# Attention value product: transposes issued one key tile ahead of the accumulation; one more triangular-inverse block assigned to GpSimd

A Trainium2 kernel in Tile, reviewed for correctness before it was run.

## The reference

~~~python
import jax, jax.numpy as jnp
from jax import lax
import numpy as np
D_MODEL = 1024
BATCH = 1
SEQ = 256
DEPTH = 1
DEC_BATCH = 1
DEC_SEQ = 2048
PAST_LEN = 128
GRID_W = 64
HEAD_DIM = 64
RWKV_WIDTH = D_MODEL // 2
RWKV_HEADS = RWKV_WIDTH // HEAD_DIM
ATT_WIDTH = D_MODEL - RWKV_WIDTH
ATT_Q_HEADS = ATT_WIDTH // HEAD_DIM
ATT_KV_HEADS = 2
ATT_GROUP = ATT_Q_HEADS // ATT_KV_HEADS
KV_WIDTH = ATT_KV_HEADS * HEAD_DIM
W_LORA = 64
A_LORA = 64
G_LORA = 128
D_FF = -(-8 * D_MODEL // (3 * 256)) * 256
Q_BLOCK = 128
ROPE_THETA = 10000.0
ROPE_PAIRS = HEAD_DIM // 4
NORM_EPS = 1e-6
LNX_EPS = 64e-5
RWKV_SPLIT = [RWKV_WIDTH, RWKV_WIDTH, RWKV_WIDTH, W_LORA, W_LORA, A_LORA, A_LORA, G_LORA]
RWKV_COLS = int(sum(RWKV_SPLIT))
ATT_SPLIT = [ATT_WIDTH, KV_WIDTH, KV_WIDTH]
IN_COLS = RWKV_COLS + int(sum(ATT_SPLIT))
RWKV_SPLIT_IDX = [int(i) for i in np.cumsum(RWKV_SPLIT)[:-1]]
ATT_SPLIT_IDX = [int(i) for i in np.cumsum(ATT_SPLIT)[:-1]]
kernel_name = 'hybrid_rwkv7_axial_gqa_encoder'
def rms_norm(x, g):
    xf = x.astype(jnp.float32)
    y = xf * lax.rsqrt(jnp.mean(xf * xf, axis=-1, keepdims=True) + NORM_EPS)
    return (y * g.astype(jnp.float32)).astype(x.dtype)
def centred_shift(z, mu_prev, mu_next):
    z_prev = jnp.pad(z[:, :-1], ((0, 0), (1, 0), (0, 0)))
    z_next = jnp.pad(z[:, 1:], ((0, 0), (0, 1), (0, 0)))
    return z + mu_prev * (z_prev - z) + mu_next * (z_next - z)
def wkv7_scan(r, decay, k, v, a_vec, b_vec, reverse):
    B, T, H, N = r.shape
    xs = tuple(jnp.swapaxes(t, 0, 1) for t in (r, decay, k, v, a_vec, b_vec))
    def step(S, inp):
        r_t, w_t, k_t, v_t, a_t, b_t = inp
        sa = jnp.einsum('bhvk,bhk->bhv', S, a_t)
        S = S * w_t[:, :, None, :] + sa[..., None] * b_t[:, :, None, :] + v_t[..., None] * k_t[:, :, None, :]
        return S, jnp.einsum('bhvk,bhk->bhv', S, r_t)
    S0 = jnp.zeros((B, H, N, N), jnp.float32)
    _, ys = lax.scan(step, S0, xs, reverse=reverse)
    return jnp.swapaxes(ys, 0, 1)
def rwkv7_mix(z, mu_prev, mu_next, k_k, k_a, r_k, w0_f, w_lora_f, w0_b, w_lora_b,
              a0_f, a_lora_f, a0_b, a_lora_b, g_lora, lnx_w, lnx_b):
    B, T, _ = z.shape
    f32 = jnp.float32
    zf = centred_shift(z.astype(f32), mu_prev.astype(f32), mu_next.astype(f32))
    r, k, v, wd_f, wd_b, ad_f, ad_b, gd = jnp.split(zf, RWKV_SPLIT_IDX, axis=-1)
    def heads(t):
        return t.reshape(B, T, RWKV_HEADS, HEAD_DIM)
    kk = heads(k * k_k.astype(f32))
    kk = kk * lax.rsqrt(jnp.maximum(jnp.sum(kk * kk, axis=-1, keepdims=True), 1e-12))
    r_h, v_h = heads(r), heads(v)
    def direction(wd, w0, w_lora, ad, a0, a_lora, reverse):
        w_log = -jax.nn.softplus(-(w0.astype(f32) + jnp.tanh(wd) @ w_lora.astype(f32))) - 0.5
        decay = heads(jnp.exp(-jnp.exp(w_log)))
        a = jax.nn.sigmoid(a0.astype(f32) + ad @ a_lora.astype(f32))
        kd = heads(k * (1.0 + (a - 1.0) * k_a.astype(f32)))
        y = wkv7_scan(r_h, decay, kd, v_h, -kk, kk * heads(a), reverse)
        return y, kd
    y_f, kd_f = direction(wd_f, w0_f, w_lora_f, ad_f, a0_f, a_lora_f, False)
    y_b, kd_b = direction(wd_b, w0_b, w_lora_b, ad_b, a0_b, a_lora_b, True)
    y = y_f + y_b
    mu = jnp.mean(y, axis=-1, keepdims=True)
    var = jnp.mean(jnp.square(y - mu), axis=-1, keepdims=True)
    yn = ((y - mu) * lax.rsqrt(var + LNX_EPS)).reshape(B, T, RWKV_WIDTH)
    yn = yn * lnx_w.astype(f32) + lnx_b.astype(f32)
    kb = 0.5 * (kd_f + kd_b)
    bonus = (jnp.sum(r_h * kb * r_k.astype(f32), axis=-1, keepdims=True) * v_h).reshape(B, T, RWKV_WIDTH)
    g = jax.nn.sigmoid(gd) @ g_lora.astype(f32)
    return ((yn + bonus) * g).astype(z.dtype)
def axial_angles(T):
    n_rows = T // GRID_W
    row = jnp.broadcast_to(jnp.arange(n_rows, dtype=jnp.float32)[:, None], (n_rows, GRID_W)).reshape(-1)
    col = jnp.broadcast_to(jnp.arange(GRID_W, dtype=jnp.float32)[None, :], (n_rows, GRID_W)).reshape(-1)
    inv = ROPE_THETA ** (-jnp.arange(ROPE_PAIRS, dtype=jnp.float32) / ROPE_PAIRS)
    return row[:, None] * inv, col[:, None] * inv
def rope_half(x, ang):
    c = jnp.cos(ang)[None, :, None, :].astype(x.dtype)
    s = jnp.sin(ang)[None, :, None, :].astype(x.dtype)
    x1, x2 = x[..., :ROPE_PAIRS], x[..., ROPE_PAIRS:]
    return jnp.concatenate([x1 * c - x2 * s, x1 * s + x2 * c], axis=-1)
def axial_rope(x, ang_row, ang_col):
    h = HEAD_DIM // 2
    return jnp.concatenate([rope_half(x[..., :h], ang_row), rope_half(x[..., h:], ang_col)], axis=-1)
def axial_gqa(z, q_gain, k_gain):
    B, T, _ = z.shape
    q, k, v = jnp.split(z, ATT_SPLIT_IDX, axis=-1)
    q = q.reshape(B, T, ATT_Q_HEADS, HEAD_DIM)
    k = k.reshape(B, T, ATT_KV_HEADS, HEAD_DIM)
    v = v.reshape(B, T, ATT_KV_HEADS, HEAD_DIM)
    ang_row, ang_col = axial_angles(T)
    q = axial_rope(rms_norm(q, q_gain), ang_row, ang_col)
    k = axial_rope(rms_norm(k, k_gain), ang_row, ang_col)
    nb = T // Q_BLOCK
    qb = q.reshape(B, nb, Q_BLOCK, ATT_KV_HEADS, ATT_GROUP, HEAD_DIM).transpose(1, 0, 2, 3, 4, 5)
    scale = HEAD_DIM ** -0.5
    def block(q_blk):
        s = jnp.einsum('bqhgd,bkhd->bhgqk', q_blk, k).astype(jnp.float32) * scale
        p = jax.nn.softmax(s, axis=-1).astype(v.dtype)
        return jnp.einsum('bhgqk,bkhd->bqhgd', p, v)
    o = lax.map(block, qb)
    return o.transpose(1, 0, 2, 3, 4, 5).reshape(B, T, ATT_WIDTH)
def encoder_layer(x, norm1_g, w_in, mu_prev, mu_next, k_k, k_a, r_k, w0_f, w_lora_f, w0_b, w_lora_b,
                  a0_f, a_lora_f, a0_b, a_lora_b, g_lora, lnx_w, lnx_b, q_gain, k_gain, w_out,
                  norm2_g, ffn_gate, ffn_up, ffn_down):
    h = rms_norm(x, norm1_g)
    z = h @ w_in
    y_rwkv = rwkv7_mix(z[..., :RWKV_COLS], mu_prev, mu_next, k_k, k_a, r_k, w0_f, w_lora_f, w0_b,
                       w_lora_b, a0_f, a_lora_f, a0_b, a_lora_b, g_lora, lnx_w, lnx_b)
    y_att = axial_gqa(z[..., RWKV_COLS:], q_gain, k_gain)
    x = x + jnp.concatenate([y_rwkv, y_att], axis=-1) @ w_out
    h = rms_norm(x, norm2_g)
    x = x + (jax.nn.silu(h @ ffn_gate) * (h @ ffn_up)) @ ffn_down
    return x
def trunk(x, layer_params, norm_f_g):
    for l in range(DEPTH):
        x = encoder_layer(x, *[p[l] for p in layer_params])
    return rms_norm(x, norm_f_g)
def setup_inputs(seed: int = 0) -> dict:
    key = jax.random.key(seed)
    ks = jax.random.split(key, 32)
    L, D, RW, H, N = DEPTH, D_MODEL, RWKV_WIDTH, RWKV_HEADS, HEAD_DIM
    nrm = jax.random.normal
    f32 = jnp.float32
    return {
        'x_prompt': nrm(ks[0], (BATCH, SEQ, D), f32),
        'x_sample': nrm(ks[1], (DEC_BATCH, DEC_SEQ, D), f32),
        'norm1_g': 1.0 + 0.02 * nrm(ks[2], (L, D), f32),
        'w_in': nrm(ks[3], (L, D, IN_COLS), f32) * D ** -0.5,
        'mu_prev': jax.random.uniform(ks[4], (L, RWKV_COLS), f32, 0.0, 0.4),
        'mu_next': jax.random.uniform(ks[5], (L, RWKV_COLS), f32, 0.0, 0.4),
        'k_k': 0.85 + 0.05 * nrm(ks[6], (L, RW), f32),
        'k_a': 1.0 + 0.05 * nrm(ks[7], (L, RW), f32),
        'r_k': 0.1 * nrm(ks[8], (L, H, N), f32),
        'w0_f': jax.random.uniform(ks[9], (L, RW), f32, -6.0, 1.0),
        'w_lora_f': 0.1 * nrm(ks[10], (L, W_LORA, RW), f32) * W_LORA ** -0.5,
        'w0_b': jax.random.uniform(ks[11], (L, RW), f32, -6.0, 1.0),
        'w_lora_b': 0.1 * nrm(ks[12], (L, W_LORA, RW), f32) * W_LORA ** -0.5,
        'a0_f': 0.1 * nrm(ks[13], (L, RW), f32),
        'a_lora_f': 0.1 * nrm(ks[14], (L, A_LORA, RW), f32) * A_LORA ** -0.5,
        'a0_b': 0.1 * nrm(ks[15], (L, RW), f32),
        'a_lora_b': 0.1 * nrm(ks[16], (L, A_LORA, RW), f32) * A_LORA ** -0.5,
        'g_lora': nrm(ks[17], (L, G_LORA, RW), f32) * G_LORA ** -0.5,
        'lnx_w': 1.0 + 0.02 * nrm(ks[18], (L, RW), f32),
        'lnx_b': 0.01 * nrm(ks[19], (L, RW), f32),
        'q_gain': 1.0 + 0.02 * nrm(ks[20], (L, HEAD_DIM), f32),
        'k_gain': 1.0 + 0.02 * nrm(ks[21], (L, HEAD_DIM), f32),
        'w_out': nrm(ks[22], (L, D, D), f32) * D ** -0.5,
        'norm2_g': 1.0 + 0.02 * nrm(ks[23], (L, D), f32),
        'ffn_gate': nrm(ks[24], (L, D, D_FF), f32) * D ** -0.5,
        'ffn_up': nrm(ks[25], (L, D, D_FF), f32) * D ** -0.5,
        'ffn_down': nrm(ks[26], (L, D_FF, D), f32) * D_FF ** -0.5,
        'norm_f_g': 1.0 + 0.02 * nrm(ks[27], (D,), f32),
    }
def reference(x_prompt, x_sample, norm1_g, w_in, mu_prev, mu_next, k_k, k_a, r_k, w0_f, w_lora_f,
              w0_b, w_lora_b, a0_f, a_lora_f, a0_b, a_lora_b, g_lora, lnx_w, lnx_b, q_gain, k_gain,
              w_out, norm2_g, ffn_gate, ffn_up, ffn_down, norm_f_g):
    layer_params = (norm1_g, w_in, mu_prev, mu_next, k_k, k_a, r_k, w0_f, w_lora_f, w0_b, w_lora_b,
                    a0_f, a_lora_f, a0_b, a_lora_b, g_lora, lnx_w, lnx_b, q_gain, k_gain, w_out,
                    norm2_g, ffn_gate, ffn_up, ffn_down)
    y_prompt = trunk(x_prompt, layer_params, norm_f_g)
    y_sample = trunk(x_sample, layer_params, norm_f_g)
    return (y_prompt, y_sample)
_drawn_inputs = setup_inputs
def setup_inputs(seed=0):
    import zlib
    import numpy as np
    out = dict(_drawn_inputs(seed))
    spreads = {}
    factors = {'norm1_g': 3.772,
     'w_lora_f': 8.0,
     'w_lora_b': 8.0,
     'a0_f': 5.224,
     'a_lora_f': 6.369,
     'a0_b': 5.217,
     'a_lora_b': 5.939,
     'lnx_w': 8.0,
     'lnx_b': 8.0,
     'q_gain': 8.0,
     'k_gain': 8.0,
     'norm2_g': 4.141,
     'norm_f_g': 3.116}
    for name, (base, spread) in spreads.items():
        noise = np.random.default_rng([zlib.crc32(name.encode()), seed]).standard_normal(out[name].shape)
        drawn = base * np.exp(spread * noise) if base else spread * noise
        out[name] = __import__('jax').numpy.asarray(drawn.astype(out[name].dtype))
    for name, factor in factors.items():
        out[name] = (out[name] * factor).astype(out[name].dtype)
    return out
~~~

## The kernel before

This version passed the check below.

Parts that the change does not touch are left out, as marked.

~~~python
from contextlib import ExitStack
import numpy as np
import concourse.bass as bass
from concourse import mybir
F32 = mybir.dt.float32
F32R = mybir.dt.float32r
BF16 = mybir.dt.bfloat16
AF = mybir.ActivationFunctionType
ALU = mybir.AluOpType
AX = mybir.AxisListType
PSUM = bass.MemoryType.PSUM
DRAM = bass.MemoryType.DRAM
P = 128
T = 2304
TP = 256
D = 1024
KD = D // P
NRW = 15
RWC = NRW * P
ATT = 768
FF = 2816
NFF = FF // P
C = 64
NCH = T // C
CDEC = float(np.exp(-0.5))
KBLOCKS = [(0, 256)] + [(256 + 512 * i, 256 + 512 * (i + 1)) for i in range(4)]
P1_CHUNKS = (2, 2, 2)
BLOCKS = [(0, 256, 2, 0), (256, 640, 0, 0), (640, 1152, 1, 0), (1152, 1408, 2, 4), (1408, 1920, 3, 0), (1920, 2304, 4, 0)]
RW_READY = ((0, 1), (2, 3), (4, 5))
CT_ORDER = (12, 13, 14, 4, 0, 8, 15, 16, 17, 18, 19, 20, 5, 1, 9, 6, 2, 10, 7, 3, 11)
NGROUP = 5
E_STEPS = 5
N_EARLY = 2
INV_POOL = ((3, 0), (1, 1), (4, 0), (2, 1))
FF_ORDER = (1, 0, 2)
ATT_ORDER = (6, 7, 8, 9, 10, 11, 0, 1, 2, 3, 4, 5, 12, 13, 14, 15, 16, 17)
RATE_E, RATE_S = 1.0, 2.75
PB, XB, W_BUFS = 23, 2, 4
ZW = T + 4
def zcol(t):
    return t + 1 if t < TP else t + 3
PV = {}
_o = 0
for _n, _w in (("mu_prev", 15), ("mu_next", 15), ("k_k", 4), ("k_a", 4), ("r_k", 4), ("w0_f", 4), ("w0_b", 4),
               ("a0_f", 4), ("a0_b", 4), ("lnx_w", 4), ("lnx_b", 4)):
    PV[_n] = (_o, _o + _w)
    _o += _w
NPV = _o
CONST_COLS = {}
_o = 0
for _n, _w in (("ident", 128), ("gmask_f", 128), ("gmask_b", 128), ("reset", 512), ("bd32", 128), ("bd64", 128),
               ("hsel", 2)):
    CONST_COLS[_n] = (_o, _o + _w)
    _o += _w
NCONST = _o
def const_arrays():
    c = np.zeros((P, NCONST), np.float32)
    def put(n, a):
        lo, hi = CONST_COLS[n]
        c[:, lo:hi] = a
    i = np.arange(P)
    put("ident", np.eye(P))
    s, t = (i % 64)[:, None], (i % 64)[None, :]
    second = i[None, :] >= 64
    put("gmask_f", np.where(second, s <= t, s < t))
    put("gmask_b", np.where(second, s >= t, s > t))
    put("reset", np.broadcast_to(np.arange(512) % C != 0, (P, 512)))
    put("bd32", (i // 32)[:, None] == (i // 32)[None, :])
    put("bd64", (i // 64)[:, None] == (i // 64)[None, :])
    put("hsel", (i // 64)[:, None] == np.arange(2)[None, :])
    tok = np.arange(2048)
    inv = 10000.0 ** (-np.arange(16, dtype=np.float32) / 16)
    row = ((tok // 64).astype(np.float32)[:, None] * inv.astype(np.float32)).astype(np.float32)
    col = ((tok % 64).astype(np.float32)[:, None] * inv.astype(np.float32)).astype(np.float32)
    cos = np.concatenate([np.cos(row), np.cos(row), np.cos(col), np.cos(col)], 1)
    sin = np.concatenate([-np.sin(row), np.sin(row), -np.sin(col), np.sin(col)], 1)
    rope = np.concatenate([cos, sin], 1).astype(np.float32)
    return c, rope
class Kern:
# ... lines 80 to 91 left out
    def consts0(self, pool):
        self.ident = pool.tile([P, P], F32, name="ident")
        self.ld(self.ident, self.a["cst"][:, 0:P])
        self.mhalf = pool.tile([P, 16], F32, name="mhalf")
        self.nc.vector.memset(self.mhalf, -0.5)
    def consts(self, pool):
        nc, a = self.nc, self.a
        cst = pool.tile([P, NCONST - P], F32, name="cst")
        self.ld(cst, a["cst"][:, P:])
        self.c = {n: cst[:, lo - P:hi - P] for n, (lo, hi) in CONST_COLS.items() if n != "ident"}
        pv = pool.tile([P, NPV], F32, name="pv")
        self.ld(pv, a["pvec"])
        self.pv = {n: pv[:, lo:hi] for n, (lo, hi) in PV.items()}
        dv = pool.tile([P, 48], F32, name="dv")
# ... lines 106 to 122 left out
    def bcast_row(self, pool, name, src, n):
        t = pool.tile([P, n], F32, name=name)
        self.ld(t, src.rearrange("(o n) -> o n", o=1).broadcast_to([P, n]))
        return t
    def rstd(self, pool, ss, n, scale, eps, tag):
        nc = self.nc
        r = pool.tile([P, n], F32, name=tag, tag=tag, bufs=4)
# ... lines 130 to 132 left out
    def split(self, pool, src, shape, tag, bufs=2, hi_eng="act", lo_eng="dve"):
        nc = self.nc
        hi = pool.tile(shape, F32R, name=tag + "h", tag=tag + "h", bufs=bufs)
        lo = pool.tile(shape, F32R, name=tag + "l", tag=tag + "l", bufs=bufs)
# ... lines 137 to 152 left out
    def row_rstd(self, sb, x_t, junk="junk"):
        junk = sb.tile([P, D], BF16, name="junk", tag=junk, bufs=1)
        ss = sb.tile([P, 1], F32, name="ss", tag="ss", bufs=2)
        self.nc.scalar.activation(out=junk, in_=x_t, func=AF.Square, accum_out=ss)
        return self.rstd(sb, ss, 1, 1.0 / D, 1e-6, "rstd")
    def norm_T(self, sb, ps, x_t, g_bc, hi, lo, j, h=None):
# ... lines 159 to 162 left out
        for q in range(2):
            tp = ps.tile([P, 4, P], F32, name="tp", tag="tp", bufs=2)
            for i in range(4):
                nc.tensor.transpose(tp[:, i, :], h[:, (q * 4 + i) * P:(q * 4 + i + 1) * P], self.ident)
            self.split_into(hi[:, q * 4:q * 4 + 4, j * P:(j + 1) * P], lo[:, q * 4:q * 4 + 4, j * P:(j + 1) * P], tp)
    def mm3(self, out, ahi, alo, bhi, blo, first, last):
        mm = self.nc.tensor.matmul
        mm(out, ahi, bhi, start=first, stop=False)
        mm(out, ahi, blo, start=False, stop=False)
        mm(out, alo, bhi, start=False, stop=last)
    def load_split(self, sb, src, shape, tag, bufs, raw_bufs, lo_eng="dve"):
        raw = sb.tile(shape, F32, name=tag + "r", tag=tag + "r", bufs=raw_bufs)
        self.ldw(raw, src)
        hi = sb.tile(shape, F32R, name=tag + "h", tag=tag + "h", bufs=bufs)
        lo = sb.tile(shape, F32R, name=tag + "l", tag=tag + "l", bufs=bufs)
        self.split_into(hi, lo, raw, lo_eng=lo_eng)
        return hi, lo
    def norm_chunks(self, c0, n, sb, ps):
        chunks = []
        for c in range(c0, c0 + n):
            hi = sb.tile([P, KD, 384], F32R, name="hThi", tag="hThi", bufs=3)
            lo = sb.tile([P, KD, 384], F32R, name="hTlo", tag="hTlo", bufs=3)
            chunks.append((hi, lo))
            for j in range(3):
                t0 = c * 384 + j * P
                if c0:
                    x_t = sb.tile([P, D], F32, name="x_t", tag="x_t", bufs=XB)
# ... lines 190 to 194 left out
    def in_proj(self, c0, chunks, sb, ps):
        nc, a = self.nc, self.a
        rope = None
        for ct in CT_ORDER:
            whi, wlo = self.load_split(sb, a["w_in"][ct].rearrange("p (k n) -> p k n", n=P), [P, KD, P], "wi", 2, 1)
            for c, (hi, lo) in enumerate(chunks, c0):
                acc = ps.tile([P, 512], F32, name="acc", tag="acc", bufs=3)
                for k in range(KD):
                    self.mm3(acc[:, :384], whi[:, k, :], wlo[:, k, :], hi[:, k, :], lo[:, k, :], k == 0, k == KD - 1)
                z = sb.tile([P, 387], F32, name="z", tag="z", bufs=3)
# ... lines 205 to 219 left out
            if ct == 20:
                rope = self.rope_phase(range(c0 * 3, (c0 + len(chunks)) * 3), sb, ps)
            elif rope:
                next(rope, None)
# ... lines 224 to 226 left out
    def qk_rope(self, t0, sb, ps):
        nc = self.nc
        dve = nc.vector
        zt = sb.tile([P, 6, P], F32, name="zt", tag="zt", bufs=1)
        for i in range(6):
            self.ld(zt[:, i, :], self.zT[NRW + i][:, zcol(t0):zcol(t0) + P])
        rp = sb.tile([P, 128], F32, name="rp", tag="rp", bufs=1)
        pos = t0 if t0 < TP else t0 - TP
        self.ld(rp, self.a["rope"][pos:pos + P, :])
        z = sb.tile([P, ATT], F32, name="zatt", tag="zatt", bufs=1)
        for q, w in ((0, 4), (4, 2)):
            tp = ps.tile([P, 4, P], F32, name="tp", tag="tp", bufs=2)
            for i in range(w):
                nc.tensor.transpose(tp[:, i, :], zt[:, q + i, :], self.ident)
            nc.scalar.copy(out=z[:, q * P:(q + w) * P], in_=tp[:, 0:w, :])
        zq = z[:, 0:640]
        w1 = sb.tile([P, 640], F32, name="w1", tag="w1", bufs=1)
        s10 = sb.tile([P, 10], F32, name="s10", tag="s10", bufs=2)
# ... lines 245 to 266 left out
    def rope_phase(self, tiles, sb, ps):
        gens = [self.qk_rope(j * P, sb, ps) for j in tiles]
        for k in range(len(gens) + 2):
            for g in gens[max(0, k - 2):k + 1]:
                next(g, None)
            yield
    def e_weights(self, e, p):
        a = self.a
        w = [e["sb"].tile([P, P], F32, name=n, tag=n, bufs=2) for n in ("wl", "al", "gl")]
        cols = slice(p * P, p * P + P)
        for i, d in enumerate("fb"):
            self.ld(w[0][i * 64:i * 64 + 64, :], a["w_lora_" + d][:, cols])
            self.ld(w[1][i * 64:i * 64 + 64, :], a["a_lora_" + d][:, cols])
        self.ld(w[2], a["g_lora"][:, cols])
        return w
    def shift(self, sb, ct, t0, n, tag, bufs=2):
        nc = self.nc
        c0 = zcol(t0)
        w = sb.tile([P, 514], F32, name="zw", tag="zw", bufs=2)
        self.ld(w[:, :n + 2], self.zT[ct][:, c0 - 1:c0 + n + 1])
        t = sb.tile([P, 512], F32, name=tag, tag=tag, bufs=bufs)[:, :n]
# ... lines 288 to 300 left out
    def e_head(self, e, p):
# ... lines 302 to 310 left out
        sq = sb.tile([P, 512], F32, name="sq", tag="sq", bufs=1)
        act(out=sq[:, :n], in_=ks, func=AF.Square, scale=self.pv["k_k"][:, pc])
        pst = ps.tile([P, 512], F32, name="pa", tag="pa", bufs=1)
        for j in range(nt):
            nc.tensor.matmul(pst[:, 2 * j:2 * j + 2], sq[:, j * P:(j + 1) * P], self.c["hsel"], start=True, stop=True)
        ss = sb.tile([P, 8], F32, name="kss", tag="kss", bufs=2)[:, :2 * nt]
        dve.tensor_scalar(out=ss, in0=pst[:, :2 * nt], scalar1=1e-12, scalar2=None, op0=ALU.max)
# ... lines 318 to 321 left out
        rb = sb.tile([P, 512], F32, name="sq", tag="sq", bufs=1)
# ... lines 323 to 326 left out
        psr = ps.tile([P, 512], F32, name="pa", tag="pa", bufs=1)
        for j in range(nt):
            nc.tensor.matmul(psr[:, j * P:(j + 1) * P], rb[:, j * P:(j + 1) * P], self.ident, start=True, stop=True)
        kkn = sb.tile([P, 512], F32, name="kkn", tag="kkn", bufs=2)[:, :n]
        dve.scalar_tensor_tensor(out=kkn, in0=ks, scalar=self.dv["nk_k"][:, pc], in1=psr[:, :n], op0=ALU.mult,
                                 op1=ALU.mult)
        yield
        psv = ps.tile([P, 512], F32, name="pa", tag="pa", bufs=1)
        for j in range(nt):
            nc.tensor.transpose(psv[:, j * P:(j + 1) * P], vs[:, j * P:(j + 1) * P], self.ident)
        vt = sb.tile([P, 512], F32, name="vt", tag="vt", bufs=1)[:, :n]
        act(out=vt, in_=psv[:, :n], func=AF.Copy)
# ... lines 339 to 342 left out
    def e_dir(self, e, p, d):
# ... lines 344 to 354 left out
        def T(tag, bufs=2, shape=(P, 512)):
            return sb.tile(list(shape), F32, name=tag, tag=tag, bufs=bufs)
        psu = ps.tile([P, 512], F32, name="pb", tag="pb", bufs=1)
        nc.tensor.matmul(psu[:, :n], q["w"][0][hs, :], q["thw"][hs, :], start=True, stop=True)
        lw = T("lw")[:, :n]
        act(out=lw, in_=psu[:, :n], func=AF.Tanh, scale=0.5, bias=self.dv["hw0_" + dn][:, pc])
        yield
        pool.tensor_scalar(out=lw, in0=lw, scalar1=0.5 * CDEC, scalar2=0.5 * CDEC, op0=ALU.mult, op1=ALU.add)
        psa = ps.tile([P, 512], F32, name="pb", tag="pb", bufs=1)
        nc.tensor.matmul(psa[:, :n], q["w"][1][hs, :], q["ads"][hs, :], start=True, stop=True)
        ta = T("ta")[:, :n]
        act(out=ta, in_=psa[:, :n], func=AF.Tanh, scale=0.5, bias=self.dv["ha0_" + dn][:, pc])
# ... lines 367 to 391 left out
        psU = ps.tile([P, 512], F32, name="pc", tag="pc", bufs=1)
        for c in range(nch):
            for h in range(2):
                rows = slice(h * 64, h * 64 + 64)
                nc.tensor.matmul(psU[rows, c * C:(c + 1) * C], bk[rows, c, 0:64], ar[rows, c, 0:64], start=True, stop=True)
        dve.tensor_tensor(out=ar[:, :, 64:128], in0=cv(rs), in1=w_in, op=ALU.mult)
        yield
# ... lines 399 to 410 left out
    def e_tail(self, e, p):
# ... lines 412 to 419 left out
        psg = ps.tile([P, 512], F32, name="pc", tag="pc", bufs=1)
        nc.tensor.matmul(psg[:, :n], q["w"][2], q["sgd"], start=True, stop=True)
        gs = sb.tile([P, 512], F32, name="gs", tag="gs", bufs=1)[:, :n]
        act(out=gs, in_=psg[:, :n], func=AF.Copy)
        gw = sb.tile([P, 512], F32, name="us", tag="us", bufs=1)[:, :n]
# ... lines 425 to 430 left out
        psb = ps.tile([P, 512], F32, name="pc", tag="pc", bufs=1)
        nc.tensor.matmul(psb[:, :n], self.c["bd64"], kds[0], start=True, stop=True)
        bg = q["vs"]
        dve.tensor_tensor(out=bg, in0=psb[:, :n], in1=q["vs"], op=ALU.mult)
# ... lines 435 to 438 left out
    def e_phase(self, sb, ps):
        units = []
        for i, blocks in enumerate(RW_READY):
            es = [dict(bi=b, t0=BLOCKS[b][0], n=BLOCKS[b][1] - BLOCKS[b][0], sb=sb, ps=ps) for b in blocks]
            units += [(e, p, i) for p in range(4) for e in es]
# ... lines 444 to 447 left out
        for _ in head(*units[0]):
            yield
        for i in range(len(units) + 1):
            gens = []
            if i > 0:
                gens.append(self.e_tail(*units[i - 1][:2]))
            if i < len(units):
                gens += [self.e_dir(*units[i][:2], 0), self.e_dir(*units[i][:2], 1)]
            if i + 1 < len(units):
                gens.append(head(*units[i + 1]))
            while gens:
                for g in list(gens):
# ... lines 460 to 462 left out
    def inv_block(self, bi, d, sb, eng):
# ... lines 464 to 469 left out
        def T(tag, shape, bufs=1):
            return sb.tile(shape, F32, name=tag, tag=tag, bufs=bufs)
# ... lines 472 to 505 left out
        for u0 in range(0, nu, 32):
# ... lines 507 to 509 left out
            self.ld(xpt, self.xpt[d][bi][u0:u0 + w].rearrange("u m s -> m u s"))
            ops.append((upq, xpt))
        for _ in range(10):
            yield
        xo = T("xo", [P, 16, 32])
        for g0 in range(0, ng, 4):
            upq, xpt = ops[g0 // 8]
            ps1 = self.inv_psum()
            for g in range(4):
                us = slice((g0 % 8 + g) * 4, (g0 % 8 + g) * 4 + 4)
                nc.tensor.matmul(ps1[:, g, :], upq[:, us, :], xpt[:, us, :], start=True, stop=True)
            am = T("am", [P, 4, P])
            nc.vector.tensor_tensor(out=am, in0=ps1, op=ALU.mult,
# ... lines 523 to 525 left out
            for g in range(4):
                nc.tensor.matmul(ps2[:, g * 32:(g + 1) * 32], am[:, g, :], xq[:, g0 + g, :], start=True, stop=True)
            nc.scalar.copy(out=xo[:, g0:g0 + 4, :].rearrange("p g t -> p (g t)"), in_=ps2)
            yield
        for k in range(4):
            self.st(x.rearrange("(g u) s t -> u s g t", u=4)[k, bl(pb), :, bl(qb)], xo[k * 32:(k + 1) * 32, :ng])
    def inverses(self, sb):
        self.ready = []
        for bi, d in ((0, 0), (4, 1), (1, 0), (3, 1), (2, 0), (2, 1), (3, 0), (1, 1), (4, 0), (0, 1)):
            eng = self.nc.gpsimd if (bi, d) in INV_POOL else self.nc.vector
            yield from self.inv_block(bi, d, sb, eng)
            self.ready.append((bi, d))
            yield
    def blk(self, c):
        bi = max(i for i in range(len(BLOCKS)) if BLOCKS[i][0] // C <= c)
        return bi, c - BLOCKS[bi][0] // C
    def scan_prep(self, d, c, sb, ps):
# ... lines 543 to 548 left out
        def T(tag, shape, bufs):
            return sb.tile(shape, F32, name=tag, tag=tag, bufs=bufs)
# ... lines 551 to 568 left out
        psgs = [ps.tile([P, 4, P], F32, name="g", tag="g", bufs=2) for _ in range(2)]
        for q in range(4):
            for e in range(2):
                rows = slice(e * 64, e * 64 + 64)
                nc.tensor.matmul(psgs[e][:, q, :], bk[rows, q, :], cl[rows, e, q, :], start=True, stop=True)
        for e in range(2):
            other = slice(64 - e * 64, 128 - e * 64)
# ... lines 576 to 581 left out
        psg = ps.tile([P, 4, P], F32, name="g", tag="g", bufs=2)
        for q in range(4):
            nc.tensor.transpose(psg[:, q, :], bk[:, q, :], self.ident)
        act.copy(out=bkt, in_=psg)
        yield
    def scan_sv(self, d, c, st, sb):
        sv = sb.tile([P, 4, 2, C], F32, name="sv", tag=f"sv{d}", bufs=2)
# ... lines 589 to 591 left out
        if st[0] is None:
            st[0] = sb.tile([P, 4, C], F32, name="sc", tag=f"sc{d}", bufs=2)
# ... lines 594 to 598 left out
    def scan_chain(self, d, c, nxt, st, first, sb, ps):
# ... lines 600 to 603 left out
        def T(tag, shape, bufs):
            return sb.tile(shape, F32, name=tag, tag=tag, bufs=bufs)
# ... lines 606 to 612 left out
        for q, e, rows in heads:
            nc.tensor.matmul(psa[rows, q, :], cl[:, e, q, 0:64], sv[:, q, e, :], start=True, stop=True)
        ry = T("ry", [P, 4, C], 2)
        act.copy(out=ry, in_=psa)
        yield
        psx = H()
        for q, e, rows in heads:
            nc.tensor.matmul(psx[rows, q, :], x[rows, q, :], ry[rows, q, :], start=True, stop=True)
        act.copy(out=sav[0:64, :, 0, :], in_=psx[0:64])
        act.copy(out=sav[0:64, :, 1, :], in_=psx[64:128])
        yield
        pss = H()
        for q, e, rows in heads:
            nc.tensor.matmul(pss[rows, q, :], bkt[:, q, rows], sav[:, q, e, :], start=True, stop=True)
        t = T("st", [P, 4, C], 1)
        dve.tensor_tensor(out=t, in0=pss, in1=st[0], op=ALU.add)
        sc = sb.tile([P, 4, C], F32, name="sc", tag=f"sc{d}", bufs=2)
# ... lines 630 to 635 left out
        for q, e, rows in heads:
            nc.tensor.matmul(psy[rows, q, :], cl[:, e, q, 64:128], sv[:, q, e, :], start=q == 0, stop=False,
                             skip_group_check=True)
        for q, e, rows in heads:
            nc.tensor.matmul(psy[rows, q, :], mrb[:, q, e, :], sav[0:64, q, e, :], start=False, stop=q == 3,
                             skip_group_check=True)
        if first:
# ... lines 643 to 657 left out
    def scan_out(self, tile, y, sb, ps):
# ... lines 659 to 661 left out
        def T(tag, shape, bufs=1):
            return sb.tile(shape, F32, name=tag, tag=tag, bufs=bufs)
# ... lines 664 to 675 left out
        pst = ps.tile([P, 2, 2, P], F32, name="g", tag="g", bufs=2)
        for k in range(2):
            for j in range(2):
                nc.tensor.transpose(pst[:, j, k, :], y[:, k, 2 * j:2 * j + 2, :].rearrange("p q c -> p (q c)"), self.ident)
        g = T("yg", [P, 2, 2, P], 1)
        bg = T("ybg", [P, 2, 2, P], 1)
# ... lines 682 to 694 left out
    def scan(self, back, sb, ps):
        self.yt, self.ydone = {}, {}
        self.hb = ps.tile([P, 2, 4, C], F32, name="hb")
        steps = []
        for lo, hi in ((4, NCH), (0, 4)):
            n = hi - lo
            sts = [[None, None], [None, None]]
            for i in range(n):
                steps.append([(d, lo + i if d == 0 else hi - 1 - i, sts[d], 2 * i < n) for d in range(2)])
        def preps(k):
            if k >= len(steps):
                return []
            for d, c, _, _ in steps[k]:
# ... lines 708 to 710 left out
        gens = preps(0)
        for k in range(len(steps) + 1):
            if k:
                for d, c, st, first in steps[k - 1]:
                    nxt = steps[k][d][1] if k < len(steps) and steps[k][d][2] is st else None
                    gens.append(self.scan_chain(d, c, nxt, st, first, sb, ps))
                gens = gens[-2:] + gens[:-2]
            while gens:
# ... lines 719 to 726 left out
    def att_kv(self, g, sb, ps):
# ... lines 728 to 730 left out
        for b, (t0, t1) in enumerate(KBLOCKS):
            w = (t1 - t0) // P
            kh = sb.tile([P, w * P], F32R, name=f"kh{b}", tag=f"kh{b}", bufs=1)
            kl = sb.tile([P, w * P], F32R, name=f"kl{b}", tag=f"kl{b}", bufs=1)
            vs = sb.tile([P, w, 2, 64], F32R, name=f"vst{b}", tag=f"vst{b}", bufs=1)
            kd = sb.tile([P, 4, 2, 64], F32, name="kdup", tag="kdup", bufs=1)
            vr = sb.tile([P, 4, 64], F32, name="vr", tag="vr", bufs=1)[:, :w]
# ... lines 738 to 740 left out
            tp = ps.tile([P, 4, P], F32, name="as", tag="as", bufs=2)
            for j in range(w):
                nc.tensor.transpose(tp[:, j, :], kd[:, j].rearrange("p a c -> p (a c)"), self.ident)
            self.split_into(kh, kl, tp[:, :w].rearrange("p j t -> p (j t)"))
            self.split_into(vs[:, :, 0, :], vs[:, :, 1, :], vr)
            kv[b] = (kh, kl, vs)
            yield kv
    def att_scores(self, g, t0, kv, sb, ps):
        nc = self.nc
        act, dve, pool = nc.scalar, nc.vector, nc.gpsimd
        parts = [0] if t0 < TP else [1, 2, 3, 4]
        nh = len(parts)
        hw = KBLOCKS[parts[0]][1] - KBLOCKS[parts[0]][0]
        def S(tag, shape, bufs=2):
            return sb.tile(shape, F32, name=tag, tag=tag, bufs=bufs)
# ... lines 756 to 758 left out
        tp = ps.tile([P, 4, P], F32, name="as", tag="as", bufs=2)
        for h in range(4):
            nc.tensor.transpose(tp[:, h, :], qd[:, h].rearrange("p a c -> p (a c)"), self.ident)
        qs = sb.tile([P, 4, P], F32R, name="qs", tag="qs", bufs=2)
        act.copy(out=qs, in_=tp)
        dve.tensor_tensor(out=qs[64:128], in0=tp[64:128], in1=qs[64:128].bitcast(F32), op=ALU.subtract)
        nm = S("nm", [P, 4, 4])[:, :, :nh]
        ls = S("ls", [P, 4, 4])[:, :, :nh]
        pt = {}
        for i in range(nh):
            kh, kl = kv[parts[i]][:2]
            for h in range(4):
                pss = ps.tile([P, 512], F32, name="as", tag="as", bufs=2)
                nc.tensor.matmul(pss[:, :hw], qs[:, h, :], kh, start=True, stop=False)
                nc.tensor.matmul(pss[:, :hw], qs[:, h, :], kl, start=False, stop=True)
                dve.tensor_reduce(out=nm[:, h, i:i + 1], in_=pss[:, :hw], axis=AX.X, op=ALU.max, negate=True)
                p_ = S("p", [P, 512], PB)
                act.activation(out=p_[:, :hw], in_=pss[:, :hw], func=AF.Exp, bias=nm[:, h, i:i + 1],
                               accum_out=ls[:, h, i:i + 1])
                pt[h, i] = p_
                yield
        bc = lambda t: t.rearrange("p (h o) -> p h o", o=1).broadcast_to([P, 4, nh])
        mx = S("mx", [P, 4])
        dve.tensor_reduce(out=mx, in_=nm, axis=AX.X, op=ALU.min)
        f = S("f", [P, 4, 4])[:, :, :nh]
        dve.tensor_tensor(out=f, in0=bc(mx), in1=nm, op=ALU.subtract)
        act.activation(out=f, in_=f, func=AF.Exp)
        dve.tensor_tensor(out=ls, in0=ls, in1=f, op=ALU.mult)
        dve.tensor_reduce(out=mx, in_=ls, axis=AX.X, op=ALU.add)
        dve.reciprocal(out=mx, in_=mx)
        dve.tensor_tensor(out=f, in0=f, in1=bc(mx), op=ALU.mult)
        for i in range(nh):
            for h in range(4):
                t = pt[h, i][:, :hw]
                pool.tensor_scalar(out=t, in0=t, scalar1=f[:, h, i:i + 1], scalar2=1.0, op0=ALU.mult, op1=ALU.mult)
        self.att_p = (pt, parts, hw // P)
    def att_values(self, g, t0, kv, p, sb, ps):
        nc = self.nc
        act, dve = nc.scalar, nc.vector
        pt, parts, nk = p
        pso = ps.tile([P, 512], F32, name="ao", tag="ao", bufs=1)
        keys = [(i, k) for i in range(len(parts)) for k in range(nk)]
        for i, k in keys:
            tp = ps.tile([P, 4, P], F32, name="at", tag="at", bufs=2)
            for h in range(4):
                nc.tensor.transpose(tp[:, h, :], pt[h, i][:, k * P:(k + 1) * P], self.ident)
            hi, lo = self.split(sb, tp.rearrange("p h q -> p (h q)"), [P, 512], "pt", bufs=3)
            lhs = kv[parts[i]][2][:, k].rearrange("p a c -> p (a c)")
            nc.tensor.matmul(pso, lhs, hi, start=(i, k) == keys[0], stop=False)
            nc.tensor.matmul(pso, lhs, lo, start=False, stop=(i, k) == keys[-1])
            yield
        o = sb.tile([C, 4, P], F32, name="ov", tag="ov", bufs=2)
        of = o.rearrange("p h q -> p (h q)")
        act.copy(out=of, in_=pso[64:128])
        dve.tensor_tensor(out=of, in0=pso[0:64], in1=of, op=ALU.add)
        for h in range(4):
            hh = g * 4 + h
            self.st(self.yT[4 + hh // 2][t0 // 768][(hh % 2) * 64:(hh % 2) * 64 + 64, t0 % 768:t0 % 768 + P], o[:, h, :])
    def attention(self, sb, ps, heads=(0, 1), tiles=ATT_ORDER):
        pend = iter(())
        for g in heads:
            for kv in self.att_kv(g, sb, ps):
                for _ in range(2):
                    next(pend, None)
                yield
            for j in tiles:
                for _ in self.att_scores(g, j * P, kv, sb, ps):
                    next(pend, None)
                    yield
                for _ in pend:
                    yield
                pend = self.att_values(g, j * P, kv, self.att_p, sb, ps)
        for _ in pend:
            yield
    def out_ffn(self, b, fsb, sb, ps):
        nc, a = self.nc, self.a
        act, dve, pool = nc.scalar, nc.vector, nc.gpsimd
        def ACC():
            return ps.tile([P, 512], F32, name="acc", tag="acc", bufs=8)
        def RAW():
            return fsb.tile([P, 1024], F32, name="wsr", tag="wsr", bufs=4)
        def HT(shape, dt=F32R):
            return fsb.tile(shape, dt, name="H", tag="H", bufs=14)
        def SP(src, tag="ws", n=1024, bufs=W_BUFS):
            hi = fsb.tile([P, n], F32R, name=tag + "h", tag=tag + "h", bufs=bufs)
            lo = fsb.tile([P, n], F32R, name=tag + "l", tag=tag + "l", bufs=bufs)
            self.split_into(hi, lo, src)
            return hi, lo
        def W(src):
            raw = RAW()
            self.ld(raw, src)
            return [t.rearrange("p (k n) -> p k n", n=512) for t in SP(raw)]
        def gain(src):
            t = sb.tile([P, D], F32, name="gain", tag="gain", bufs=1)
# ... lines 853 to 856 left out
        for k in range(KD):
# ... lines 858 to 860 left out
            self.split_into(t[:, 0, :], t[:, 1, :], raw)
            y.append(t)
            if k % 2:
                wo.append(W(a["w_out"][k // 2, 0]))
        xw = []
        for j in range(6):
            t = sb.tile([P, D], F32, name="xw", tag="xw", bufs=6)
            self.ld(t, self.x_rows(b * 768 + j * P, P))
            xw.append(t)
        def part(acc, j, k):
            js = slice(j * P, j * P + P)
# ... lines 872 to 880 left out
        B = [[None, None], [None, None]]
# ... lines 882 to 888 left out
        def load(u):
            if u < len(units):
                w, f = units[u]
                raws[u] = RAW(), RAW()
                for i in range(2):
                    self.ld(raws[u][i], a[w][f + i])
        def weights(u):
            r0, r1 = raws.pop(u)
            a11, a12, a21, a22 = r0[:, 0:512], r0[:, 512:], r1[:, 0:512], r1[:, 512:]
            s = sb.tile([P, 4, 512], F32, name="sw", tag="sw", bufs=1)
            pool.tensor_tensor(out=s[:, 0, :], in0=a21, in1=a22, op=ALU.add)
            k4 = lambda t: t.rearrange("p (k n) -> p k n", n=P)
            out = []
            def add(hl):
                for i in range(0, hl[0].shape[-1], 512):
                    out.append([k4(t[:, i:i + 512]) for t in hl])
            add(SP(r0))
            yield out
# ... lines 907 to 919 left out
        def turn(j):
            t, jj = j // 3, j % 3
            for q in range(2):
                tp = ACC().rearrange("p (i t) -> p i t", t=P)
                for i in range(4):
                    nc.tensor.transpose(tp[:, i, :], hs[j][:, (q * 4 + i) * P:(q * 4 + i + 1) * P], self.ident)
                act.copy(out=B[q][t][:, :, jj * P:jj * P + P], in_=tp)
        for j in range(6):
            acc[j] = ACC()
# ... lines 929 to 933 left out
            if jj == 0:
                for q in range(2):
                    B[q][t] = sb.tile([P, 4, 384], F32, name="cg", tag="cg", bufs=4)
            r = self.row_rstd(sb, xw[j])
            h = HT([P, D], F32)
            dve.scalar_tensor_tensor(out=h, in0=xw[j], scalar=r, in1=g2, op0=ALU.mult, op1=ALU.mult)
            hs.append(h)
            if j >= 2:
                turn(j - 2)
# ... lines 943 to 949 left out
        def product(acc, x, y_, first):
            for k in range(4):
                for i, (l, r) in enumerate(((0, 0), (0, 1), (1, 0))):
                    nc.tensor.matmul(acc, x[l][:, k, :], y_[r][:, k, :], start=first and k == 0 and i == 0,
                                     stop=k == 3 and i == 2, skip_group_check=True)
        class Unit:
            def __init__(self, u, wt):
                self.up, self.wt = units[u][0] == "ffn_up", wt
                self.A, self.B, self.D, self.E = (None,) * 4
                self.c = sb.tile([P, 4, 384], F32, name="cg", tag="cg", bufs=4)
            def done(self, i, x, fi, ti):
                c = self.c[:, i, :]
                dve.tensor_tensor(out=c, in0=x, in1=c, op=ALU.add)
                if not self.up:
                    th = sb.tile([P, 384], F32, name="th", tag="th", bufs=2)
# ... lines 965 to 969 left out
            def steps(self):
                if self.up:
                    self.hp = [sb.tile([P, 768], F32, name="hid", tag="xw", bufs=6) for _ in range(2)]
# ... lines 973 to 984 left out
                yield
                product(A, wt[3], ops["t2"], False)
                act.copy(out=c[:, 1, :], in_=A)
                yield
                product(Dk, wt[4], ops["b22"], False)
                self.done(1, Dk, 0, 1)
                yield
                product(A, wt[5], ops["t3"], False)
                act.copy(out=c[:, 3, :], in_=A)
                self.done(2, A, 1, 1)
                yield
                E = acc()
# ... lines 997 to 1004 left out
        turn(5)
        wt.append(next(wts[1]))
        (b11, b12), (b21, b22) = B
        sub = lambda out, x, y_: dve.tensor_tensor(out=out, in0=x, in1=y_, op=ALU.subtract)
# ... lines 1009 to 1032 left out
        ring = {}
        for u, (w, f) in enumerate(units):
            if u == 0:
                continue
            load(u + 2)
            nw = weights(u + 1) if u + 1 < len(units) else iter(())
            if u == 1:
                unit, pr = u1, p1
# ... lines 1041 to 1060 left out
        for n in range(2):
            acc = [ACC() for _ in range(6)]
            order_f = [keep, keep + 2] + list(range(0, keep, 2)) if n == 0 else list(range(0, NFF, 2))
            for fi, f in enumerate(order_f):
# ... lines 1065 to 1073 left out
                for i in range(2):
                    t = HT([P, 2, 768])
                    self.split_into(t[:, 0, :], t[:, 1, :], src[i])
                    hs.append(t)
                order = [(i, j) for i in range(2) for j in range(6)]
                if fi == NFF // 2 - 1:
# ... lines 1080 to 1086 left out
                if n == 0 and fi == 3:
                    for j in range(6):
                        xw[j] = sb.tile([P, D], F32, name="xw", tag="xw", bufs=6)
# ... lines 1090 to 1101 left out
    def setup_dram(self, dr):
        self.yd = [dr.tile([P, 4, C], F32, name=f"yd{c}") for c in range(NCH)]
        self.yT = [[dr.tile([P, 768], F32, name=f"yT{k}{b}") for b in range(3)] for k in range(KD)]
        ng = [sum((b - a) // C for a, b, g, _ in BLOCKS if g == i) for i in range(NGROUP)]
        nu = [8 * n for n in ng]
        self.xd = [[dr.tile([4, 2, nu[i] // 8, C, C], F32, name=f"xd{d}{i}") for i in range(NGROUP)] for d in range(2)]
        self.xpt = [[dr.tile([nu[i], 32, 32], F32, name=f"xpt{d}{i}") for i in range(NGROUP)] for d in range(2)]
        self.xq = [[dr.tile([nu[i], 32, 32], F32, name=f"xq{d}{i}") for i in range(NGROUP)] for d in range(2)]
        nb = range(len(BLOCKS))
        nch = [(b - a) // C for a, b, _, _ in BLOCKS]
        self.ard = [[dr.tile([4, P, nch[i] * P], F32, name=f"ard{d}{i}") for i in nb] for d in range(2)]
        self.bkd = [[dr.tile([4, P, nch[i] * P], F32, name=f"bkd{d}{i}") for i in nb] for d in range(2)]
        self.ud = [[dr.tile([4, 2, ng[i], C, C], F32, name=f"ud{d}{i}") for i in range(NGROUP)] for d in range(2)]
        self.vtd = [dr.tile([BLOCKS[i][1] - BLOCKS[i][0], 512], F32, name=f"vtd{i}") for i in nb]
        self.gdr = [dr.tile([P, T], F32, name=f"gdr{p}") for p in range(4)]
        self.bgd = [dr.tile([P, T], F32, name=f"bgd{p}") for p in range(4)]
        self.zT = [dr.tile([P, ZW], F32, name=f"zT{i}") for i in range(NRW + 6)]
        self.qd = dr.tile([T, 512], F32, name="qd")
        self.kd = dr.tile([T, 128], F32, name="kd")
        self.xs = [dr.tile([6, P, D], F32, name=f"xs{b}") for b in range(3)]
        self.hd = [dr.tile([NFF, P, 768], F32, name=f"hd{b}") for b in range(3)]
        self.vd = dr.tile([T, 128], F32, name="vd")
# ... lines 1124 to 1126 left out
    def rope_consts(self, pool):
        nc = self.nc
        self.gains = pool.tile([P, 640], F32, name="gains")
# ... lines 1130 to 1135 left out
    def build(self):
        tc, nc = self.tc, self.nc
        with ExitStack() as es:
            dr = es.enter_context(tc.tile_pool(name="dr", bufs=1, space=DRAM))
            self.setup_dram(dr)
            cp0 = es.enter_context(tc.tile_pool(name="cp0", bufs=1))
            def pools(st, name, side=None):
                c = st.enter_context(tc.tile_pool(name=name + "c", bufs=1, reuse_waits="tile", side=side))
                sb = st.enter_context(tc.tile_pool(name=name, bufs=1, reuse_waits="tile", side=side))
                ps = st.enter_context(tc.tile_pool(name=name + "p", bufs=1, space=PSUM, reuse_waits="tile", side=side))
# ... lines 1146 to 1150 left out
            cp = st_c.enter_context(tc.tile_pool(name="cp", bufs=1, reuse_waits="tile", side="right"))
            c, sb, ps = pools(st_p1, "in", "left")
            first = [sum(P1_CHUNKS[:i]) for i in range(len(P1_CHUNKS))]
            norms = [self.norm_chunks(c0, n, sb, ps) for c0, n in zip(first, P1_CHUNKS)]
            chunks = [None] * len(first)
            with tc.tile_pool(name="x0", bufs=1, reuse_waits="tile", side="right") as xp:
                self.x0 = [xp.tile([P, D], F32, name=f"x0{j}") for j in range(3 * P1_CHUNKS[0])]
# ... lines 1158 to 1165 left out
            self.wc = [cp.tile([P, 4, NCH], F32, name=f"wc{d}") for d in range(2)]
# ... lines 1167 to 1169 left out
            eg = self.e_phase(esb, eps)
            for i, c0 in enumerate(first):
                for n, ct in enumerate(self.in_proj(c0, chunks[i], sb, ps)):
                    if ct in (8, 9, 10, 11):
                        self.projected = (i, ct - 8)
                    for _ in range(E_STEPS):
                        next(eg, None)
                    if i + 1 < len(first):
                        chunks[i + 1] = next(norms[i + 1], chunks[i + 1])
            st_p1.close()
            _, asb, aps = pools(st_at, "at", "left")
            back = self.inverses(st_iv.enter_context(tc.tile_pool(name="iv", bufs=1, reuse_waits="tile", side="left")))
            self.inv_psum = lambda: eps.tile([P, 4, P], F32, name="pc", tag="pc", bufs=1)
            next(back)
            att = self.attention(asb, aps)
            def beside(g, rate):
                due = 0.0
                for _ in g:
                    if g is eg and len(self.ready) < N_EARLY:
                        next(back)
                    due += rate
# ... lines 1191 to 1195 left out
            with ExitStack() as st:
                c, sb, ps = pools(st, "sc", "right")
                self.inv_psum = lambda: ps.tile([P, 4, P], F32, name="g", tag="g", bufs=2)
# ... lines 1199 to 1204 left out
            fr = st_ff.enter_context(tc.tile_pool(name="fr", bufs=1, reuse_waits="tile", side="right"))
# ... lines 1206 to 1214 left out
_PARAMS = ("x_prompt", "x_sample", "norm1_g", "w_in", "w_lora_f", "w_lora_b", "a_lora_f", "a_lora_b", "g_lora",
# ... lines 1216 to 1232 left out
def kernel(**inputs):
# ... lines 1234 to 1236 left out
    arr = lay_out(inputs)
    nc = _bacc.Bacc("TRN2", target_bir_lowering=False, num_devices=1)
    a = {n: nc.dram_tensor("in_" + n, v.shape, mybir.dt.from_np(v.dtype), kind="ExternalInput").ap()
         for n, v in arr.items()}
    o = {n: nc.dram_tensor("out_" + n, (s, D), F32, kind="ExternalOutput").ap()
# ... lines 1242 to 1247 left out
~~~

## The change

In `att_values`, the four probability transposes and the hi/lo split of key tile n+1 are now issued before the two matmuls of key tile n. TensorE then has transposes to run while ScalarE and VectorE evacuate the previous tile, instead of waiting for each split. Separately, the first inverse block, `(0, 0)`, moves its elementwise work from VectorE to GpSimd to relieve VectorE while the RWKV phase and attention overlap.

~~~diff
--- before.py
+++ after.py
@@ -30,9 +30,9 @@
 CT_ORDER = (12, 13, 14, 4, 0, 8, 15, 16, 17, 18, 19, 20, 5, 1, 9, 6, 2, 10, 7, 3, 11)
 NGROUP = 5
 E_STEPS = 5
 N_EARLY = 2
-INV_POOL = ((3, 0), (1, 1), (4, 0), (2, 1))
+INV_POOL = ((0, 0), (3, 0), (1, 1), (4, 0), (2, 1))
 FF_ORDER = (1, 0, 2)
 ATT_ORDER = (6, 7, 8, 9, 10, 11, 0, 1, 2, 3, 4, 5, 12, 13, 14, 15, 16, 17)
 RATE_E, RATE_S = 1.0, 2.75
 PB, XB, W_BUFS = 23, 2, 4
@@ -797,16 +797,20 @@
         act, dve = nc.scalar, nc.vector
         pt, parts, nk = p
         pso = ps.tile([P, 512], F32, name="ao", tag="ao", bufs=1)
         keys = [(i, k) for i in range(len(parts)) for k in range(nk)]
-        for i, k in keys:
+        def turned(i, k):
             tp = ps.tile([P, 4, P], F32, name="at", tag="at", bufs=2)
             for h in range(4):
                 nc.tensor.transpose(tp[:, h, :], pt[h, i][:, k * P:(k + 1) * P], self.ident)
-            hi, lo = self.split(sb, tp.rearrange("p h q -> p (h q)"), [P, 512], "pt", bufs=3)
+            return self.split(sb, tp.rearrange("p h q -> p (h q)"), [P, 512], "pt", bufs=3)
+        hl = [turned(*keys[0])]
+        for n, (i, k) in enumerate(keys):
+            if n + 1 < len(keys):
+                hl.append(turned(*keys[n + 1]))
             lhs = kv[parts[i]][2][:, k].rearrange("p a c -> p (a c)")
-            nc.tensor.matmul(pso, lhs, hi, start=(i, k) == keys[0], stop=False)
-            nc.tensor.matmul(pso, lhs, lo, start=False, stop=(i, k) == keys[-1])
+            for m, t in enumerate(hl[n]):
+                nc.tensor.matmul(pso, lhs, t, start=n + m == 0, stop=n + m == len(keys))
             yield
         o = sb.tile([C, 4, P], F32, name="ov", tag="ov", bufs=2)
         of = o.rearrange("p h q -> p (h q)")
         act.copy(out=of, in_=pso[64:128])
~~~

## The check

The check is the build for the chip, then a run in the instruction-level simulator with its race detector on. The run must end, and the outputs must be finite and agree with the reference within bounds. The ways it can end:

A. it passes
B. a data race: two accesses to the same memory (SBUF, PSUM or DRAM) that nothing orders, a PSUM bank conflict among them
C. a semaphore race: a wait that different increments can meet, or an increment or clear that is not ordered with a wait and can change what the wait sees
D. deadlock or hang: instructions wait on each other for ever, whether the build finds the cycle, the simulator stops, or the run times out
E. NaN or inf turns up in an output or on the way
F. wrong values: finite, but they differ from the reference by more than the check allows
G. a read of memory that was never written or still holds another tile's data, or an access out of bounds
H. the build refuses the kernel: no space, an operand or instruction that the hardware rules do not allow, or a check of the builder such as low-precision accumulation
I. the chip stops the program with an error

## The review, before the run

**Rotation of `at` and `pt` slots (highest risk).** The PE trace was T0, M0, T1, M1. It becomes T0, T1, M0, T2, M1, and so on.
- Tag `at` has `bufs=2`. T(n+2) needs the slot of tile n, whose only readers are the ScalarE copy and VectorE subtract in `split`, both traced before T(n+2).
- Tags `pth`/`ptl` have `bufs=3`. At step n, tiles n and n+1 are live. Tile n+3 is first written at step n+2, after M(n) and M(n+1) were traced.
- No slot waits on a later instruction, so lookahead one fits with a slot to spare.
- `hl` keeps Python references to all split tiles. A slot is freed by its accessors, not by references: the old `pt` dict already held 16 `p` tiles while their slots were reused.

**Accumulation flags.** `start=n + m == 0` holds only for n=0, m=0. `stop=n + m == len(keys)` needs n=len−1, m=1, since n never reaches len.
- Sample tiles have 16 keys: stop at 15+1.
- Prompt tiles have 2 keys: (0,0), (0,1), (1,0), (1,1) give sums 0, 1, 1, 2, so one start and one stop.
- hi still precedes lo. `split` was unpacked as `hi, lo`, so `enumerate(hl[n])` yields exactly those two.
- Other work between start and stop writes other banks. The Trainium skill's PSUM page limits a start's clearing to the bank and quadrants it writes, and `pso` has its own `ao` bank.

**PSUM budget.** `at` 2 + `as` 2 + `ao` 1 + `pa`/`pb`/`pc` 3 = 8 banks, unchanged.

**`ao`, `bufs=1`.** The first write of the new `pso` follows the previous tile's `act.copy` and `tensor_tensor` reads. `for _ in pend` drains the old generator before a new one is bound.

**`p` tiles, `PB=23`.** A sample tile holds 16, leaving 7 free. The 8th new tile needs `pt[0, 0]`, last read by key 3's transposes. Those are now traced at step 3 instead of 4, so pressure falls slightly. Prompt transitions hold at most 20.

**Head switch.** `att_kv` for g=1 first-writes `vst1` (`bufs=1`) while the last g=0 values still have keys 2 and 3 to read from the old `vst1`.
- That needs reordering, but it already did: two `next(pend, None)` calls per block, as before.
- The outstanding matmuls depend on `at`, `pt`, `ao`, old `vst1` and old `p` tiles. None depends on `as`, `kdup`, `vr` or the new `vst`, so the lookahead closes no cycle.

**Yield count.** There is still one yield per key and the same tail, so the interleaving with `eg` and `back` does not shift.

**Indices and closures.** `turned` has its own `i`, `k`, `h`, `tp`. `lhs` uses the loop's `i, k`, matching `hl[n]`. The last trip appends nothing, so `keys[n + 1]` stays in range.

**Inverse (0, 0) on GpSimd.** The skill's PSUM page says GpSimd has no access to PSUM. In the visible part of `inv_block`, PSUM is read by `nc.vector.tensor_tensor(out=am, in0=ps1...` and `nc.scalar.copy(... in_=ps2)`, independent of `eng`.
- Group 0 has 6 chunks, 48 units. Group 4 has the same count, and `(4, 0)` already runs on GpSimd with the same d, so shapes and opcodes are proven.
- Block order and the `ready` list are unchanged.
- `pc` (`bufs=1`) is shared with `e_phase`, so a slower inverse can stall `psU`/`psg`. The inverse depends on earlier-traced data, so this costs time and forms no cycle.
- `(0, 0)` makes the first writes into the `iv` pool, over space freed by `st_p1`. `reuse_waits="tile"` orders those whatever the engine.

**Numerics.** The products and their order are the same, and the inverse stays fp32.

**Least trusted.** The hidden body of `inv_block` (lines 472–505): as the first user of a reused pool it now has a different engine, and an engine-dependent branch there cannot be seen.

Chances: A 89%, B 2%, C 1%, D 4%, E 0.5%, F 1%, G 1%, H 1%, I 0.5%.

Forecast: A.

## The result

The version passed the check. It also gave the right result on a Trainium2 chip.

## Which parts matter

Each of these was run through the same check:

- the change without its part at lines 34 to 34 (from `INV_POOL = ((3, 0), (1, 1), (4, 0), (2, 1))`) of the kernel before: passed the check

## Why

Three of the four combinations of the two parts are shown to pass: the kernel before, the attention part alone (the version without its line-34 part), and both together. The inverse part alone over the old loop is not run.

**`at`, two slots.** Number the trips of the values loop n = 0, 1, and so on. Trip n traces T(n+1) and then M(n). T(n+2) is traced in trip n+1 and takes the slot of tile n. That slot is read only through `self.split(sb, tp.rearrange("p h q -> p (h q)"), [P, 512], "pt", bufs=3)`, called inside `turned` before it returns. The holder is thus earlier in code order than the waiter, and nothing it needs comes later.

**`pth` and `ptl`, three slots.** While M(n) is traced, only tiles n and n+1 are live. Tile n+3 is first written in trip n+2, and M(n), the last reader of tile n, was traced in trip n. One slot is spare. A lookahead of three or more tiles with the same counts would trace a write ahead of the matmul that frees its slot. It would then lean on reordering, or be found as a deadlock when the kernel is built (not run).

**Accumulation into `pso`.** `start=n + m == 0` is true once. `stop=n + m == len(keys)` is true once, at n = len−1 and m = 1, since n never reaches `len(keys)`. The sums are 0, 1, 1, 2 for the two prompt keys, and the stop falls at 15 + 1 for the sixteen sample keys. A plausible slip is `start=n == 0`. The lo matmul of the first key would then overwrite its hi product, and unless a check on open groups refused it, the result would be finite but wrong (not run). Another is taking `lhs` from the lookahead's indices. The loop's own `i, k` go with `hl[n]`, and `turned` has its own locals, so the pairing holds.

**`p` tiles, `PB` = 23.** A sample tile holds 16, which leaves 7 free. Before the eighth new tile is traced, the scores loop has advanced the pending generator seven times. Transposes of keys 0 to 7 are then traced, while the first four old tiles need only keys 0 to 3. The sixteenth new tile reuses the ninth old one, last read by key 11, after fifteen steps. The lookahead moves these reads one step earlier.

**Head switch.** Here a write does precede its holder in code order. Block b of `att_kv` is traced after 2b steps, and old `vst{b}` (`bufs=1`) is read by keys 4(b−1) to 4b−1. For b = 1, keys 2 and 3 come later in code; for b = 2, 3 and 4, all four keys do. The new write waits for those later matmuls. They need `at`, `pt`, old `p` tiles and `pso`, never the new `vst`, so there is no cycle, provided that ready work may pass the blocked write. The matmul trace order here is the same as in the kernel before, which passed. The change only brings one transpose group and split forward.

**Inverse block (0, 0).** The visible PSUM readers name their engines: `nc.vector.tensor_tensor(out=am, in0=ps1, ...` and `nc.scalar.copy(... in_=ps2)`. They do not follow `eng`. `(4, 0)`, with the same 6 chunks, 48 units and direction, already ran on GpSimd. Had those readers used `eng`, GpSimd would have been handed a PSUM operand, but the earlier `INV_POOL` entries would have met that first.

**Not settled.** No timing is shown, so neither part's gain is known. The order the scheduler really chose at the head switch is not shown. Neither are the full bodies of `split` and `inv_block`.

## On a chip

The version gave the right result on a Trainium2 chip, so the values are not left open for that run; speed is. The Trainium skill, "SBUF — State Buffer", says VectorE and GpSimd can block each other over a shared port pair, so moving block (0, 0) to GpSimd may relieve VectorE less than intended; no timing shown tells.

## The review in hindsight

The forecast of A was right. It was decided by pairing each slot's last reader with the trip that traces it: "Tile n+3 is first written at step n+2, after M(n) and M(n+1) were traced", together with the written-out flag sums for two and sixteen keys. Comparing `(0, 0)` with `(4, 0)`, which has the same size and direction, supported the engine change, though the left-out body rightly stayed the least trusted part.

One count is incomplete. Under the head switch only `vst1` is examined, "while the last g=0 values still have keys 2 and 3 to read". The two `next(pend, None)` calls per block put `vst2`, `vst3` and `vst4` ahead of all four of their old readers, so the tighter cases went uncounted. The argument given, that the outstanding matmuls need no new `vst`, covers them as well, and the conclusion stands.

Step numbers also shift base: "step n" counts from 0 in the slot section, while "step 3 instead of 4" counts from 1.

## What to carry to other kernels

When a loop is changed to issue the next trip's producer before this trip's consumer, write out the new trace and check for each tag that the last reader of the reused tile is traced before the write that takes its slot. When start and stop flags are rewritten as index sums, evaluate them for the shortest and the longest loop. When work moves to GpSimd, find every PSUM operand and confirm that the code gives it to an engine other than GpSimd; a block of equal size already running there is evidence that the shapes and instructions are accepted, not that the new order of work is safe.
